# A change to a kernel

A Trainium2 kernel in Tile for eight cores. Each change is traced through the code before it is run; then its result is given, and at the end why.

## The inputs

From the reference program:

~~~python
D_MODEL = 2048
BATCH = 1
SEQ = 512
DEPTH = 1
HEAD_DIM = 128
SB_HEADS = 6
SB_WIDTH = SB_HEADS * HEAD_DIM
SC_GROUPS = 4
SC_WIDTH = SC_GROUPS * HEAD_DIM
GDN_HEADS = 6
GDN_WIDTH = GDN_HEADS * HEAD_DIM
D_MIX = SB_WIDTH + SC_WIDTH + GDN_WIDTH
SC_CONV = 3
GDN_CONV = 4
GDN_CHUNK = 64
SB_BLOCK = 128
D_FF = 4 * D_MODEL
RMS_EPS = 1e-6
L2_EPS = 1e-6
IN_DIM = 3 * SB_WIDTH + 3 * SC_WIDTH + 3 * GDN_WIDTH + GDN_WIDTH + 2 * GDN_HEADS
kernel_name = "hybrid_sb_conv_gdn_block"
_drawn_inputs = setup_float32
def setup_float32(seed: int = 0) -> dict:
    key = jax.random.key(0)
    ks = jax.random.split(key, 14)
    f32 = jnp.float32
    x = jax.random.normal(ks[0], (BATCH, SEQ, D_MODEL), f32)
    norm1_w = 1.0 + 0.02 * jax.random.normal(ks[1], (DEPTH, D_MODEL), f32)
    w_in = jax.random.normal(ks[2], (DEPTH, D_MODEL, IN_DIM), f32) * D_MODEL ** -0.5
    sc_conv_w = jax.random.normal(ks[3], (DEPTH, SC_CONV, SC_WIDTH), f32) * SC_CONV ** -0.5
    gdn_conv_w = jax.random.normal(ks[4], (DEPTH, GDN_CONV, 3 * GDN_WIDTH), f32) * GDN_CONV ** -0.5
    gdn_a_log = jnp.log(jax.random.uniform(ks[5], (DEPTH, GDN_HEADS), f32, 1.0, 16.0))
    dt = jnp.exp(jax.random.uniform(ks[6], (DEPTH, GDN_HEADS), f32, np.log(1e-3), np.log(1e-1)))
    gdn_dt_bias = dt + jnp.log(-jnp.expm1(-dt))
    gdn_norm_w = 1.0 + 0.02 * jax.random.normal(ks[7], (DEPTH, HEAD_DIM), f32)
    w_out = jax.random.normal(ks[8], (DEPTH, D_MIX, D_MODEL), f32) * D_MIX ** -0.5
    norm2_w = 1.0 + 0.02 * jax.random.normal(ks[9], (DEPTH, D_MODEL), f32)
    w_up = jax.random.normal(ks[10], (DEPTH, D_MODEL, D_FF), f32) * D_MODEL ** -0.5
    w_down = jax.random.normal(ks[11], (DEPTH, D_FF, D_MODEL), f32) * D_FF ** -0.5
    final_norm_w = 1.0 + 0.02 * jax.random.normal(ks[12], (D_MODEL,), f32)
    return {"x": x, "norm1_w": norm1_w, "w_in": w_in, "sc_conv_w": sc_conv_w,
            "gdn_conv_w": gdn_conv_w, "gdn_a_log": gdn_a_log, "gdn_dt_bias": gdn_dt_bias,
            "gdn_norm_w": gdn_norm_w, "w_out": w_out, "norm2_w": norm2_w, "w_up": w_up,
            "w_down": w_down, "final_norm_w": final_norm_w}
def setup_float32(seed=0):
    import zlib
    import numpy as np
    out = dict(_drawn_inputs(seed))
    spreads = {}
    factors = {'norm1_w': 2.745,
     'gdn_a_log': 3.216,
     'gdn_norm_w': 30.075,
     'norm2_w': 11.215,
     'final_norm_w': 8.488}
    for name, (base, spread) in spreads.items():
        noise = np.random.default_rng([zlib.crc32(name.encode()), seed]).standard_normal(out[name].shape)
        drawn = base * np.exp(spread * noise) if base else spread * noise
        out[name] = __import__('jax').numpy.asarray(drawn.astype(out[name].dtype))
    for name, factor in factors.items():
        out[name] = (out[name] * factor).astype(out[name].dtype)
    return out
def setup_inputs():
    return {k: jnp.asarray(v).astype(jnp.bfloat16) for k, v in setup_float32(0).items()}
~~~

## The kernel

This version passes the check below. Parts that the changes do not touch are left out, as marked.

~~~python
import numpy as np
import ml_dtypes
from concourse import mybir
import concourse.bass as bass
BF = mybir.dt.bfloat16
F32 = mybir.dt.float32
U16 = mybir.dt.uint16
ALU = mybir.AluOpType
ACT = mybir.ActivationFunctionType
GROUPS = [list(range(8))]
def input_shard_spec():
    ax = ("core_a", "core_b", "hbm")
    return {
        "w_out": (None, None, ax),
        "w_up": (None, None, ax),
        "w_down": (None, ax, None),
    }
def _consts():
    i = np.arange(128)
    r, c = i[:, None], i[None, :]
    mats = {}
    mats["ident"] = (r == c)
# ... lines 23 to 34 left out
def kernel(tc, ins, outs):
    E = mybir.EngineType
    with (
        tc.sbuf_pool(name="sb", bufs=1) as sb,
        tc.psum_pool(name="ps", bufs=8) as pp,
    ):
        with tc.manual_schedule(engines={E.SP, E.Pool, E.PE}):
            rest = _mixer(tc, ins, outs, sb, pp)
        with tc.manual_schedule(engines={E.PE, E.Activation, E.DVE, E.Pool, E.SP}):
            rest()
def _mixer(tc, ins, outs, sb, pp):
    nc = tc.nc
    why = "pid is in range(8), so the value is in range for every core"
    def within(v, lo, hi):
        return nc.s_assert_within(v, lo, hi, skip_runtime_bounds_check_because=why)
# ... lines 50 to 53 left out
    def psum(name, dt=F32):
        n = 512 if dt == F32 else 1024
        return pp.tile([128, n], dt, name=name, tag="ps")
    def bcast(dst, srct, **kw):
        with tc.collective(replica_groups=GROUPS, shared_outs=[dst], sems=1) as cc:
            inc = cc.remote_dma_broadcast_einops(dst, srct, remote_sem=cc.sems[0], **kw)
            cc.wait_inc(cc.sems[0], inc, acquire=[dst])
# ... lines 61 to 64 left out
    cm = sb.tile([128, nconst, 128], BF, name="cm")
    C = {n: cm[:, k, :] for k, n in enumerate(names)}
    ident = C["ident"]
    nc.sync.dma_start(out=cm[:, 0:3, :], in_=cview[:, 0:3, :])
    prow1 = sb.tile([16, 128], BF, name="prow1")
    xp = []
    for j in range(4):
        if j % 2 == 0:
            xt_ = sb.tile([128, 2, 4, 512], BF, name="x%d" % j, tag="A%d" % (j // 2))
        xp.append(xt_[:, j % 2])
    def load_x(j):
        nc.sync.dma_start(out=xp[j], in_=x[0, :, 512 * j:512 * j + 512].rearrange("(b p) c -> p b c", p=128))
    load_x(0)
    nc.sync.dma_start(out=prow1[:], in_=ins["norm1_w"][0, :].rearrange("(k p) -> k p", p=128))
    pid = nc.partition_id()
    isB = within(pid // 6, 0, 1)
# ... lines 81 to 84 left out
    wtok = sb.tile([128, 16, 130], BF, name="wtok", tag="wtok")
    wab = sb.tile([128, 16, 12], BF, name="wab")
    wt = [None] * 6
    for t in (1, 0, 4, 5, 2, 3):
        if t in (1, 4, 2):
            wpair = sb.tile([128, 2, 16, 128], BF, name="wp%d" % t, tag="wp%d" % {1: 0, 4: 1, 2: 2}[t])
        wt[t] = wpair[:, 0 if t in (1, 4, 2) else 1]
    def woff(t):
        return within(hh * 128 + offA[t] + isB * (offB[t] - 512 - offA[t]), 0, 6796)
    def load_w(dst, off, j, n=4):
        nc.sync.dma_start(out=dst[:, n * j:n * j + n, 0:128], in_=w_in[0, 128 * n * j:128 * n * (j + 1), bass.ds(off, 128)].rearrange("(k p) c -> p k c", p=128))
    tokoff = within(hh * 128 + 1536, 0, 6796)
    off1 = woff(1)
    load_w(wt[1], off1, 0)
    load_x(1)
    load_w(wtok, tokoff, 0)
    nc.sync.dma_start(out=wab[:], in_=w_in[0, :, 6912:6924].rearrange("(k p) c -> p k c", p=128))
    load_w(wt[1], off1, 1)
    load_x(2)
    load_w(wtok, tokoff, 1)
    load_w(wt[1], off1, 2)
    load_x(3)
    load_w(wtok, tokoff, 2)
    load_w(wt[1], off1, 3)
    load_w(wtok, tokoff, 3)
    for t in (0, 2, 4, 3, 5):
        off = woff(t)
        for j in range(2):
            load_w(wt[t], off, j, 8)
        if t == 0:
            nc.sync.dma_start(out=cm[:, 3:nconst, :], in_=cview[:, 3:nconst, :])
    xo = sb.tile([128, 4, 256], BF, name="xo")
    nc.sync.dma_start(out=xo[:], in_=x[0, :, bass.ds(pid * 256, 256)].rearrange("(b p) c -> p b c", p=128))
    wout = sb.tile([128, 16, 256], BF, name="wout")
    nc.sync.dma_start(out=wout[:], in_=ins["w_out"][0].rearrange("(k p) c -> p k c", p=128))
    fw8 = sb.tile([8, 256], BF, name="fw8")
    nc.sync.dma_start(out=fw8[:], in_=ins["final_norm_w"][:].rearrange("(c e) -> c e", e=256))
    wup = sb.tile([128, 16, 1024], BF, name="wup")
    for q in range(4):
        nc.sync.dma_start(out=wup[:, :, 256 * q:256 * q + 256], in_=ins["w_up"][0, :, 256 * q:256 * q + 256].rearrange("(k p) c -> p k c", p=128))
    hTt = [sb.tile([128, 8, 512], BF, name="hT%d" % u, tag="A%d" % (2 + u)) for u in range(2)]
    def hT(k):
        return hTt[k // 8][:, k % 8, :]
    NR = 12 + 6 + 1 + 2
    prow = sb.tile([NR, 128], BF, name="prow")
    gcw = ins["gdn_conv_w"]
    abp = sb.tile([128, 2], BF, name="abp")
    for t in (1, 0, 2):
        nc.gpsimd.dma_start(out=prow[4 * t:4 * t + 4, :], in_=gcw[0, :, bass.ds(hh * 128 + t * 768, 128)])
    nc.gpsimd.dma_start(out=abp[:, 0:1], in_=ins["gdn_a_log"][0:1, bass.ds(hh, 1)].to_broadcast((128, 1)))
    nc.gpsimd.dma_start(out=abp[:, 1:2], in_=ins["gdn_dt_bias"][0:1, bass.ds(hh, 1)].to_broadcast((128, 1)))
    for t in range(2):
        nc.gpsimd.dma_start(out=prow[12 + 3 * t:15 + 3 * t, :], in_=ins["sc_conv_w"][0, :, bass.ds(sg * 128 + t * 256, 128)])
    nc.gpsimd.dma_start(out=prow[18:19, :], in_=ins["gdn_norm_w"][:, :])
    nc.gpsimd.dma_start(out=prow[19:21, :], in_=ins["norm2_w"][0, bass.ds(pid * 256, 256)].rearrange("(k p) -> k p", p=128))
    def const_tile(shape, v, name, dt=F32, eng=nc.vector):
        t = sb.tile(shape, dt, name=name)
        eng.memset(t[:], v)
        return t
# ... lines 144 to 149 left out
    wz = sb.tile([128, 512], BF, name="wz", tag="h3")
    nc.vector.memset(wz[:], 0.0)
    c13 = const_tile([128, 128], 2.0 ** -13, "c13", BF)
    predi = sb.tile([128, 1], F32, name="predi")
    pm = sb.tile([128, 256], U16, name="pm")
    iot = sb.tile([128, 8], F32, name="iot")
# ... lines 156 to 160 left out
    for t in range(3):
        ut[t] = sb.tile([128, 515], BF, name="u%d" % t)
# ... lines 163 to 168 left out
    pc1 = sb.tile([128, 16], F32, name="pc1")
    nc.vector.tensor_copy(pc1[:], p1p[:, 0:16])
    st = sb.tile([128, 4, 4], F32, name="st")
    tps = []
    kps = []
    def stats(j):
        for tb in range(4):
            jq = sb.tile([128, 512], BF, name="jq", tag="f%d" % tb)
            if tb % 2 == 0:
                nc.scalar.activation(jq[:], xp[j][:, tb, :], ACT.Square, accum_out=st[:, tb, j:j + 1])
            else:
                nc.vector.scalar_tensor_tensor(jq[:], xp[j][:, tb, :], 1.0, xp[j][:, tb, :], ALU.mult, ALU.mult, accum_out=st[:, tb, j:j + 1])
    def xpose(j):
        for g in range(2):
            xtp = psum("xtp", BF)
            for kk in range(2):
                for tb in range(4):
                    nc.tensor.transpose(xtp[:, kk * 512 + tb * 128:kk * 512 + tb * 128 + 128], xp[j][:, tb, (2 * g + kk) * 128:(2 * g + kk + 1) * 128], ident)
            for kk in range(2):
                k = 4 * j + 2 * g + kk
                if kk == 0:
                    nc.vector.tensor_scalar(hT(k), xtp[:, kk * 512:(kk + 1) * 512], pc1[:, k:k + 1], None, ALU.mult)
                else:
                    nc.scalar.activation(hT(k), xtp[:, kk * 512:(kk + 1) * 512], ACT.Copy, scale=pc1[:, k:k + 1])
    def key(j):
        if j == 0:
            kps.append(psum("kps"))
        for k in range(4 * j, 4 * j + 4):
            nc.tensor.matmul(kps[0][:], wt[1][:, k, :], hT(k), start=(k == 0), stop=(k == 15))
    def tok(j):
        if j == 0:
            for i in range(2):
                nc.vector.tensor_copy(wtok[:, :, 128 + i:129 + i], wab[:, :, bass.ds(hh + 6 * i, 1)])
            tps.extend(psum("tps%d" % tb) for tb in range(4))
        for k in range(4 * j, 4 * j + 4):
            for tb in range(4):
                nc.tensor.matmul(tps[tb][:, 0:130], hT(k)[:, tb * 128:(tb + 1) * 128], wtok[:, k, :], start=(k == 0), stop=(k == 15))
    xpose(0)
    stats(0)
    key(0)
    xpose(1)
    stats(1)
    tok(0)
    key(1)
    xpose(2)
    stats(2)
    tok(1)
    key(2)
    stats(3)
    xpose(3)
    pcolp = psum("pcolp", BF)
    nc.tensor.transpose(pcolp[:, 0:NR], prow[:], ident[0:NR, 0:NR])
    pcol = sb.tile([128, NR], F32, name="pcol")
    nc.vector.tensor_copy(pcol[:], pcolp[:, 0:NR])
    tok(2)
    key(3)
    rsum = sb.tile([128, 4], F32, name="rsum")
    nc.vector.tensor_reduce(rsum[:], st[:], mybir.AxisListType.X, ALU.add)
    r1 = sb.tile([128, 4], F32, name="r1")
    nc.scalar.activation(r1[:], rsum[:], ACT.Ln, bias=e6[:], scale=1.0 / 2048)
    nc.scalar.activation(r1[:], r1[:], ACT.Exp, scale=-0.5)
    rhl = sb.tile([128, 2, 4], BF, name="rhl")
    nc.vector.tensor_copy(rhl[:, 0, :], r1[:])
    nc.vector.tensor_tensor(rhl[:, 1, :], r1[:], rhl[:, 0, :], ALU.subtract)
    rdg = []
    for u in range(2):
        rd = sb.tile([128, 4, 128], BF, name="rdg%d" % u, tag="h%d" % u)
        nc.vector.tensor_tensor(rd[:], ident.unsqueeze(1).to_broadcast((128, 4, 128)), rhl[:, u, :].unsqueeze(2).to_broadcast((128, 4, 128)), ALU.mult)
        rdg.append(rd)
    rbp = psum("rbp")
    for u in range(2):
        nc.tensor.matmul(rbp[:], ones[:], rdg[u][:].rearrange("p a b -> p (a b)"), start=(u == 0), stop=(u == 1))
    rbc = sb.tile([128, 512], F32, name="rbc")
    nc.scalar.copy(rbc[:], rbp[:])
    tok(3)
    diag = sb.tile([128, 12, 128], BF, name="diag")
    for k in (4, 5, 6, 7, 0, 1, 2, 3, 8, 9, 10, 11):
        eng = nc.vector if 4 <= k < 8 else nc.gpsimd
        eng.tensor_scalar(diag[:, k, :], ident, pcol[:, k:k + 1], None, ALU.mult)
    nea = sb.tile([128, 1], F32, name="nea")
    nc.scalar.activation(nea[:], abp[:, 0:1], ACT.Exp)
    dtb = sb.tile([128, 1], F32, name="dtb")
    nc.vector.tensor_copy(dtb[:], abp[:, 1:2])
    nc.vector.tensor_tensor(ut[1][:, 3:515], kps[0][:], rbc[:], ALU.mult)
    ab = sb.tile([128, 2, 4], F32, name="ab")
# ... lines 254 to 256 left out
    g1 = sb.tile([128, 4], F32, name="g1")
    nc.vector.tensor_scalar(g1[:], ab[:, 0, :], dtb[:, 0:1], 30.0, ALU.add, ALU.min)
    nc.scalar.activation(g1[:], g1[:], ACT.Exp)
    nc.scalar.activation(g1[:], g1[:], ACT.Ln, bias=one[:])
    gg = sb.tile([128, 4], F32, name="gg")
    nc.vector.scalar_tensor_tensor(gg[:], ab[:, 0, :], dtb[:, 0:1], g1[:], ALU.add, ALU.max)
    nc.vector.tensor_scalar(gg[:], gg[:], nea[:, 0:1], None, ALU.mult)
    ghl = sb.tile([128, 2, 4], BF, name="ghl")
    nc.vector.tensor_copy(ghl[:, 0, :], gg[:])
    nc.vector.tensor_tensor(ghl[:, 1, :], gg[:], ghl[:, 0, :], ALU.subtract)
    G = []
    for u in range(2):
        gt = sb.tile([128, 4, 128], BF, name="G%d" % u, tag="h%d" % u)
        nc.vector.tensor_tensor(
            gt[:], C["triu"].unsqueeze(1).to_broadcast((128, 4, 128)),
            ghl[:, u, :].unsqueeze(2).to_broadcast((128, 4, 128)), ALU.mult)
        G.append(gt)
    beta = sb.tile([128, 4], F32, name="beta")
    nc.scalar.activation(beta[:], ab[:, 1, :], ACT.Exp, scale=-1.0)
    sv = sb.tile([128, 4, 128], BF, name="sv")
    for tb in range(4):
        nc.scalar.activation(sv[:, tb, :], tps[tb][:, 0:128], ACT.Copy, scale=r1[:, tb:tb + 1])
    work = []
    def fill(n):
        for _ in range(min(n, len(work))):
            work.pop(0)()
    def queue_proj(t, done, h=None):
        box = []
        sl = slice(0, 512) if h is None else slice(h * 256, (h + 1) * 256)
        n = sl.stop - sl.start
        def mm(k):
            if k == 0:
                box.append(psum("proj%d" % t))
            nc.tensor.matmul(box[0][:, 0:n], wt[t][:, k, :], hT(k)[:, sl], start=(k == 0), stop=(k == 15))
            if k == 15:
                done(box[0], sl)
        for k in range(16):
            work.append(lambda k=k: mm(k))
    def conv(t):
        ps = psum("conv%d" % t)
        for i in range(4):
            nc.tensor.matmul(ps[:], diag[:, 4 * t + i, :], ut[t][:, i:i + 512], start=(i == 0), stop=(i == 3))
        return ps
    def sigmoid(src, name, n=512):
        e = sb.tile([128, n], F32, name=name, tag="acc")
        nc.scalar.activation(e[:], src, ACT.Exp, scale=-1.0)
        nc.vector.tensor_scalar(e[:], e[:], 1e30, None, ALU.min)
        nc.scalar.activation(e[:], e[:], ACT.Ln, bias=one[:])
        nc.scalar.activation(e[:], e[:], ACT.Exp, scale=-1.0)
        return e
    def silu(cp, dst, name):
        e = sigmoid(cp[:], "e" + name)
        nc.vector.tensor_tensor(dst, cp[:], e[:], ALU.mult)
    def evac_u(t):
        return lambda ps, sl: nc.vector.tensor_tensor(ut[t][:, 3:515], ps[:], rbc[:], ALU.mult)
    sq_ = sb.tile([128, 512], BF, name="sbq")
    sk_ = sb.tile([128, 512], BF, name="sbk")
    zraw = sb.tile([128, 512], BF, name="zraw")
    def evac_sq(ps, sl):
        nc.vector.scalar_tensor_tensor(sq_[:], ps[:], 128.0 ** -0.5, rbc[:], ALU.mult, ALU.mult)
    def evac_sk(ps, sl):
        nc.vector.tensor_tensor(sk_[:, sl], ps[:, 0:256], rbc[:, sl], ALU.mult)
        nc.vector.tensor_tensor(ysc[0][:, sl], accs[0][:, sl], sk_[:, sl], ALU.mult)
    def evac_z(ps, sl):
        nc.vector.tensor_tensor(zraw[:, sl], ps[:, 0:256], rbc[:, sl], ALU.mult)
        sz = sigmoid(zraw[:, sl], "ez", 256)
        nc.vector.scalar_tensor_tensor(zg[:, sl], zraw[:, sl], pcol[:, 18:19], sz[:], ALU.mult, ALU.mult)
        nc.vector.tensor_tensor(ysc[1][:, sl], accs[1][:, sl], zraw[:, sl], ALU.mult)
    ysc = [sb.tile([128, 512], BF, name="ysc%d" % j) for j in range(2)]
    accs = [None, None]
    zg = sb.tile([128, 512], BF, name="zg")
    queue_proj(0, evac_u(0))
    queue_proj(2, evac_u(2))
    queue_proj(4, evac_sq)
    fill(4)
    cp = conv(1)
    kT = sb.tile([128, 512], BF, name="kT")
    silu(cp, kT[:], "k")
    nc.vector.tensor_scalar(beta[:], beta[:], 1e30, 1.0, ALU.min, ALU.add)
    nc.vector.reciprocal(beta[:], beta[:])
    fill(7)
    dN = psum("dN")
    for c in range(4):
        for u in range(2):
            nc.tensor.matmul(dN[:, c * 128:(c + 1) * 128], G[u][:, c, :], C["sgt"], start=(u == 0), stop=(u == 1))
    Ds = sb.tile([128, 4, 128], BF, name="Ds", tag="h2")
# ... lines 343 to 350 left out
            nc.tensor.matmul(smp[:, 4 * n:4 * n + 4], m, ghl[:, u, :], start=(u == 0), stop=(u == 1))
    eg = sb.tile([128, 12], F32, name="eg")
    nc.scalar.activation(eg[:], smp[:, 0:12], ACT.Exp)
    fill(4)
    ksq = sb.tile([128, 512], BF, name="ksq", tag="ksq")
    nc.scalar.activation(ksq[:], kT[:], ACT.Square)
    kkp = psum("kkp")
# ... lines 358 to 362 left out
    ssk = sb.tile([128, 4], F32, name="ssk")
    nc.vector.tensor_scalar(ssk[:], ssp[:, 0:4], 1e-6, None, ALU.add)
    nrk2 = sb.tile([128, 4], F32, name="nrk2")
    nc.vector.reciprocal(nrk2[:], ssk[:])
    nc.vector.scalar_tensor_tensor(nrk2[:], nrk2[:], -1.0, beta[:], ALU.mult, ALU.mult)
    nM = sb.tile([128, 4, 128], BF, name="nM", tag="h3")
    for c in range(4):
        nc.vector.scalar_tensor_tensor(nM[:, c, :], kkp[:, c * 128:(c + 1) * 128], nrk2[:, c:c + 1], Ds[:, c, :], ALU.mult, ALU.mult)
    fill(4)
    DTi = sb.tile([128, 4, 128], BF, name="DTi")
    nc.scalar.activation(DTi[:].rearrange("p a b -> p (a b)"), dT[:], ACT.Exp)
    nc.gpsimd.tensor_tensor(DTi[:], DTi[:], C["triu"].unsqueeze(1).to_broadcast((128, 4, 128)), ALU.mult)
# ... lines 375 to 377 left out
    ebc = sb.tile([128, 512], BF, name="ebc")
    nc.scalar.activation(ebc[:], bcp[:], ACT.Exp)
    ktp = psum("ktp", BF)
    for c in range(4):
        nc.tensor.transpose(ktp[:, c * 128:(c + 1) * 128], kT[:, c * 128:(c + 1) * 128], ident)
    kbs = sb.tile([128, 4], F32, name="kbs")
    nkb = sb.tile([128, 4, 128], BF, name="nkb")
    kdc = sb.tile([128, 4, 128], BF, name="kdc")
    ktv = ktp[:, 0:512].rearrange("p (c d) -> p c d", c=4)
    fill(6)
    TT = [None, None]
    Tn = [None, None]
    qT = sb.tile([128, 512], BF, name="qT")
    qsq = sb.tile([128, 512], BF, name="qsq")
    qd = sb.tile([128, 512], BF, name="qd")
    AT = sb.tile([128, 4, 128], BF, name="AT")
    vT = sb.tile([128, 512], BF, name="vT", tag="ksq")
    vb = sb.tile([128, 4, 128], BF, name="vb")
    rk = sb.tile([128, 4], F32, name="rk")
    for s in (1, 2, 4, 8, 16, 32, 64):
        Rs = []
        for pr in range(2):
            rp = psum("rp")
            for c in range(2):
                sl = slice(c * 128, (c + 1) * 128)
                rhs = ident if s == 1 else TT[pr][:, c, :]
                nc.tensor.matmul(rp[:, sl], ident, ident, start=True, stop=False)
                nc.tensor.matmul(rp[:, sl], nM[:, 2 * pr + c, :], rhs, start=False, stop=True)
            R = sb.tile([128, 2, 128], BF, name="R_%d_%d" % (s, pr), tag="R%d" % pr, bufs=2)
            nc.vector.tensor_tensor(
                R[:], rp[:, 0:256].rearrange("p (c d) -> p c d", c=2),
                C["lv%d" % s].unsqueeze(1).to_broadcast((128, 2, 128)), ALU.mult)
            Rs.append(R)
            fill(1)
        if s == 1:
            nc.vector.tensor_tensor(kbs[:], nrk2[:], eg[:, 0:4], ALU.mult)
# ... lines 414 to 416 left out
        for pr in range(2):
            R = Rs[pr]
# ... lines 419 to 428 left out
            else:
                nt = sb.tile([128, 2, 128], BF, name="TT_%d_%d" % (s, pr), tag="TT%d" % pr, bufs=2)
                nc.scalar.copy(nt[:].rearrange("p a b -> p (a b)"), tp[:, 0:256])
                TT[pr] = nt
            if s < 64:
                nt2 = sb.tile([128, 2, 128], BF, name="T_%d_%d" % (s, pr), tag="T%d" % pr, bufs=2)
# ... lines 435 to 453 left out
        if s == 32:
            vtp = psum("vtp", BF)
            for c in range(4):
                nc.tensor.transpose(vtp[:, c * 128:(c + 1) * 128], vT[:, c * 128:(c + 1) * 128], ident)
            nc.vector.tensor_tensor(vb[:], vtp[:, 0:512].rearrange("p (c d) -> p c d", c=4), rk[:].unsqueeze(2).to_broadcast((128, 4, 128)), ALU.mult)
    fill(len(work))
    nWT = sb.tile([128, 4, 128], BF, name="nWT")
    for pr in range(2):
        wp = psum("wp")
        for c in range(2):
            nc.tensor.matmul(wp[:, c * 128:(c + 1) * 128], nkb[:, 2 * pr + c, :], TT[pr][:, c, :], start=True, stop=True)
        nc.scalar.copy(nWT[:, 2 * pr:2 * pr + 2, :].rearrange("p a b -> p (a b)"), wp[:, 0:256])
    def sc_acc(j, a0, a1):
        ch = sb.tile([128, 514], BF, name="ch%d" % j, tag="ch")
        nc.gpsimd.memset(ch[:, 0:2], 0.0)
        nc.gpsimd.tensor_tensor(ch[:, 2:514], a0, a1, ALU.mult)
        acc = sb.tile([128, 512], F32, name="acc%d" % j)
        tmp = sb.tile([128, 512], F32, name="tmp%d" % j, tag="tmp")
        scl = 128.0 ** 0.5 if j == 1 else 1.0
        nc.gpsimd.tensor_scalar(acc[:], ch[:, 0:512], pcol[:, 12 + 3 * j:13 + 3 * j], scl, ALU.mult, ALU.mult)
        for i in (1, 2):
            nc.gpsimd.tensor_scalar(tmp[:], ch[:, i:i + 512], pcol[:, 12 + 3 * j + i:13 + 3 * j + i], scl, ALU.mult, ALU.mult)
            nc.gpsimd.tensor_tensor(acc[:], acc[:], tmp[:], ALU.add)
        return acc
    accs[0] = sc_acc(0, ut[0][:, 3:515], ut[1][:, 3:515])
    accs[1] = sc_acc(1, sq_[:], ut[2][:, 3:515])
    for h in range(2):
        queue_proj(3, evac_z, h)
        queue_proj(5, evac_sk, h)
    BANKS = [(0, (0, 1)), (1, (0, 1)), (1, (2, 3))]
    zt, spt, wT = [], [], []
    def sb_z(bi):
        h, kbs_ = BANKS[bi]
        z = psum("z%d" % bi)
        zt.append(z)
        n = 0
        for i, kb in enumerate(kbs_):
            q0 = max(kb * 128, h * 256)
            w = (h + 1) * 256 - q0
            nc.tensor.matmul(z[:, n:n + w], sk_[:, kb * 128:(kb + 1) * 128], sq_[:, q0:q0 + w], start=(i == 0), stop=False, skip_group_check=True)
            if kb * 128 == q0:
                nc.tensor.matmul(z[:, n:n + 128], ident, C["mneg"], start=False, stop=False, skip_group_check=True)
            n += w
        t30 = sb.tile([128, 512], F32, name="t30_%d" % bi, tag=("e0", "e1", "acc")[bi])
        nc.vector.tensor_scalar(t30[:, 0:n], z[:, 0:n], 30.0, None, ALU.min)
        nc.scalar.activation(t30[:, 0:n], t30[:, 0:n], ACT.Exp)
        nc.scalar.activation(t30[:, 0:n], t30[:, 0:n], ACT.Ln, bias=one[:])
        sp_ = sb.tile([128, 512], BF, name="spt%d" % bi, tag="f%d" % bi)
        nc.vector.tensor_tensor(sp_[:, 0:n], z[:, 0:n], t30[:, 0:n], ALU.max)
        spt.append(sp_)
    def region(h, kb):
        bi = 0 if h == 0 else 1 + kb // 2
        q0 = max(kb * 128, h * 256)
        off = 0 if kb % 2 == 0 else 256
        return bi, off, q0, (h + 1) * 256 - q0
    def sb_sums(h):
        nk = 2 * h + 2
        for kb in range(nk):
            bi, off, q0, w = region(h, kb)
            for jb in range(kb, nk):
                bj, offj, qj, wj = region(h, jb)
                d = off + qj - q0
                nc.tensor.matmul(zt[bi][:, d:d + wj], C["ntri"] if jb == kb else nones[:], spt[bj][:, offj:offj + wj], start=False, stop=(jb == nk - 1), skip_group_check=True)
        for bi, (hb, kbs_) in enumerate(BANKS):
            if hb == h:
                n = 512 if kbs_ == (0, 1) and h == 1 else 384
                w_ = sb.tile([128, 512], BF, name="wT%d" % bi, tag="h%d" % bi)
                nc.scalar.activation(w_[:, 0:n], zt[bi][:, 0:n], ACT.Exp)
                wT.append(w_)
    ysend = [sb.tile([128, 2, 256], BF, name="ysend%d" % h) for h in range(2)]
    def sb_out(h):
        hsl = slice(h * 256, (h + 1) * 256)
        yp = psum("yp%d" % h)
        nk = 2 * h + 2
        for kb in range(nk):
            bi, off, q0, w = region(h, kb)
            nc.tensor.matmul(yp[:, 256 - w:256], sv[:, kb, :], wT[bi][:, off:off + w], start=(kb == 0), stop=(kb == nk - 1))
        nc.scalar.copy(ysend[h][:, 1, :], yp[:, 0:256])
        nc.vector.copy_predicated(ysend[h][:, 1, :], pm[:], ysc[0][:, hsl])
    st_ = {"S": None}
    def scan_a(c):
        pr, cc_ = c // 2, c % 2
        S = st_["S"]
        vnp = psum("vnp")
        st_["vnp"] = vnp
        nc.tensor.matmul(vnp[:, 0:128], TT[pr][:, cc_, :], vb[:, c, :], start=True, stop=(c == 0))
        if c > 0:
            nc.tensor.matmul(vnp[:, 0:128], nWT[:, c, :], S[:], start=False, stop=True)
        vn = sb.tile([128, 128], BF, name="vn%d" % c, tag="vn", bufs=2)
        nc.vector.tensor_copy(vn[:], vnp[:, 0:128])
        st_["vn"] = vn
    def scan_b(c):
        pr, cc_ = c // 2, c % 2
        S, vn, vnp = st_["S"], st_["vn"], st_["vnp"]
        if c < 3:
            nc.tensor.matmul(vnp[:, 128:256], kdc[:, c, :], vn[:], start=True, stop=True)
            Sn = sb.tile([128, 128], BF, name="S%d" % c, tag="S", bufs=2)
            if c == 0:
                nc.vector.tensor_copy(Sn[:], vnp[:, 128:256])
            else:
                nc.vector.scalar_tensor_tensor(Sn[:], S[:], eg[:, 8 + c:9 + c], vnp[:, 128:256], ALU.mult, ALU.add)
        if cc_ == 0:
            st_["op"] = psum("op")
        osl = st_["op"][:, cc_ * 128:(cc_ + 1) * 128]
        nc.tensor.matmul(osl, vn[:], AT[:, c, :], start=True, stop=(c == 0))
        if c > 0:
            nc.tensor.matmul(osl, S[:], qd[:, c * 128:(c + 1) * 128], start=False, stop=True)
        if c < 3:
            st_["S"] = Sn
    ozs = {}
    def norm_a(pr):
        hsl = slice(pr * 256, (pr + 1) * 256)
        op = st_["op"]
        osq = sb.tile([128, 256], BF, name="osq%d" % pr)
        nc.scalar.activation(osq[:], op[:, 0:256], ACT.Square)
        oz = sb.tile([128, 256], F32, name="oz%d" % pr, tag="oz%d" % pr)
        nc.vector.tensor_tensor(oz[:], op[:, 0:256], zg[:, hsl], ALU.mult)
        ozs[pr] = oz, osq
    def norm_b(pr):
        hsl = slice(pr * 256, (pr + 1) * 256)
        oz, osq = ozs[pr]
        mp = psum("mp")
        nc.tensor.matmul(mp[:, 0:256], c13[:], qsq[:, hsl], start=True, stop=False)
        nc.tensor.matmul(mp[:, 0:256], meanm[:], osq[:], start=False, stop=True)
        rr = sb.tile([128, 256], F32, name="rr%d" % pr, tag="rr%d" % pr)
        nc.scalar.activation(rr[:], mp[:, 0:256], ACT.Ln, bias=e10[:])
        nc.scalar.activation(rr[:], rr[:], ACT.Exp, scale=-0.5)
        nc.vector.tensor_tensor(ysend[pr][:, 0, :], oz[:], rr[:], ALU.mult)
        nc.vector.copy_predicated(ysend[pr][:, 0, :], pm[:], ysc[1][:, hsl])
    yT = []
    def send_y(h):
        yf = sb.tile([128, 8, 2, 256], BF, name="yT%d" % h, tag="yT%d" % h)
        bcast(yf[:], ysend[h][:], repeat="R p j t -> S p R j t")
        yT.append(yf)
    def dummy(n):
        d = psum("dummy")
        for _ in range(n):
            nc.tensor.matmul(d[:], ones[:], hTt[0][:, 0, :], start=True, stop=True)
    fill(4)
    scan_a(0)
    fill(6)
    scan_b(0)
    fill(6)
    scan_a(1)
    fill(8)
    scan_b(1)
    fill(8)
    sb_z(0)
    scan_a(2)
    norm_a(0)
    fill(12)
    scan_b(2)
    sb_sums(0)
    norm_b(0)
    fill(6)
    sb_out(0)
    fill(len(work))
    send_y(0)
    sb_z(1)
    sb_z(2)
    scan_a(3)
    scan_b(3)
    norm_a(1)
    norm_b(1)
    sb_sums(1)
    sb_out(1)
    send_y(1)
    dummy(8)
    def rest():
        x1T = []
        xr1 = []
        ops = {}
        for h in range(2):
            for m in range(2):
                ops[h, m] = psum("op%d%d" % (h, m))
        x1o = sb.tile([128, 4, 256], BF, name="x1o", tag="e0")
        for h in range(2):
            xs1 = sb.tile([128, 2, 256], BF, name="xs1_%d" % h)
            xr = sb.tile([128, 2, 256], BF, name="xr1_%d" % h, tag="f%d" % h)
            xr1.append(xr)
            for m in range(2):
                msl = slice(m * 128, (m + 1) * 128)
                ps = ops[h, m]
                for r in range(8):
                    for jj in range(2):
                        kb = r if jj == 1 else (10 + r if r < 6 else r + 2)
                        nc.tensor.matmul(ps[:, 0:256], wout[:, kb, msl], yT[h][:, r, jj, :], start=(r == 0 and jj == 0), stop=False)
                for b in range(2):
                    nc.tensor.matmul(ps[:, b * 128:(b + 1) * 128], xo[:, 2 * h + b, msl], ident, start=False, stop=(b == 1))
                nc.scalar.activation(xs1[:, m, :], ps[:, 0:256], ACT.Copy, scale=pcol[:, 19 + m:20 + m])
                nc.vector.tensor_copy(xr[:, m, :], ps[:, 0:256])
            xf = sb.tile([128, 8, 2, 256], BF, name="x1T%d" % h, tag="wp%d" % h)
            bcast(xf[:], xs1[:], repeat="R p j t -> S p R j t")
            x1T.append(xf)
        wdn = []
        for q in range(4):
            wd = sb.tile([128, 2, 2048], BF, name="wdn%d" % q, tag="A%d" % q)
            nc.sync.dma_start(out=wd[:], in_=ins["w_down"][0, 256 * q:256 * q + 256, :].rearrange("(k p) c -> p k c", p=128))
            wdn.append(wd)
        for h in range(2):
            xtp1 = psum("xtp1", BF)
            for b in range(2):
                for m in range(2):
                    nc.tensor.transpose(xtp1[:, b * 256 + m * 128:b * 256 + (m + 1) * 128], xr1[h][:, m, b * 128:(b + 1) * 128], ident)
            nc.vector.tensor_copy(x1o[:, 2 * h:2 * h + 2, :].rearrange("p a b -> p (a b)"), xtp1[:, 0:512])
        x1f = sb.tile([128, 4, 256], BF, name="x1f", tag="e1")
        bcast(x1f[:], x1o[:], rearrange="R (S a) t e -> S (a R) t e")
        fwp = psum("fwp")
        nc.tensor.matmul(fwp[:, 0:256], C["sel8"][0:8, :], fw8[:], start=True, stop=True)
        fw = sb.tile([128, 256], F32, name="fw")
        nc.scalar.copy(fw[:], fwp[:, 0:256])
        blk8f = sb.tile([128, 128], F32, name="blk8f")
        nc.vector.tensor_copy(blk8f[:], C["blk8"])
        act = [sb.tile([128, 8, 256], BF, name="act%d" % h) for h in range(2)]
        r2 = sb.tile([128, 4], F32, name="r2")
        s2 = sb.tile([128, 4], F32, name="s2")
        for h in range(2):
            for f in range(8):
                ps = psum("up")
                for k in range(16):
                    nc.tensor.matmul(ps[:, 0:256], wup[:, k, f * 128:(f + 1) * 128], x1T[h][:, k // 2, k % 2, :], start=(k == 0), stop=(k == 15))
                rl = sb.tile([128, 256], F32, name="rl", tag=("oz0", "oz1", "rr0")[f % 3])
                nc.scalar.activation(rl[:], ps[:, 0:256], ACT.Relu)
                nc.vector.tensor_tensor(act[h][:, f, :], rl[:], rl[:], ALU.mult)
                if h == 1 and f == 2:
                    for b in range(4):
                        jk = sb.tile([128, 256], BF, name="jk", tag="jk", bufs=2)
                        nc.scalar.activation(jk[:], x1f[:, b, :], ACT.Square, accum_out=s2[:, b:b + 1])
                if h == 1 and f == 4:
                    s2p = psum("s2p")
                    nc.tensor.matmul(s2p[:, 0:4], blk8f[:], s2[:], start=True, stop=True)
                    nc.vector.tensor_scalar(r2[:], s2p[:, 0:4], 1.0 / 2048, 1e-6, ALU.mult, ALU.add)
                    nc.vector.reciprocal(r2[:], r2[:])
        rcvs = {}
        def down(b):
            last = b == 3
            part = sb.tile([128, 2, 8, 128] if last else [128, 2048], BF, name="part%d" % b, tag=("wp2", "yT0")[b % 2])
            rcv = sb.tile([128, 2, 8, 128] if last else [128, 8, 256], BF, name="rcv%d" % b, tag=("yT1", "wp0")[b % 2])
            rcvs[b] = rcv
            for n in range(4):
                ps = psum("dn")
                for f in range(8):
                    wv = wdn[f // 2][:, f % 2, :]
                    if last:
                        mv = wv.rearrange("p (c u e) -> p c u e", c=8, u=2)[:, (n % 2) * 4:(n % 2) * 4 + 4, n // 2, :]
                    else:
                        mv = wv[:, n * 512:(n + 1) * 512]
                    nc.tensor.matmul(ps[:], act[b // 2][:, f, (b % 2) * 128:(b % 2) * 128 + 128], mv, start=(f == 0), stop=(f == 7))
                    if f == 7 and b > 0 and n == 1:
                        fin_a(b - 1)
                    if f == 3 and b > 0 and n == 3:
                        fin_b(b - 1)
                dst = part[:, n // 2, (n % 2) * 4:(n % 2) * 4 + 4, :].rearrange("p c e -> p (c e)") if last else part[:, n * 512:(n + 1) * 512]
                if n % 2 == 0:
                    nc.vector.tensor_copy(dst, ps[:])
                else:
                    nc.scalar.copy(dst, ps[:])
                if last and n % 2 == 1:
                    bcast(rcv[:, n // 2], part[:, n // 2], rearrange="R (S a) c e -> S (a c) R e")
            if b > 0:
                send_out(b - 1)
            if not last:
                bcast(rcv[:], part[:], rearrange="R (S a) (c e) -> S (a c) R e", sizes={"e": 256})
        fins = {}
        def fin_a(b):
            last = b == 3
            rcv = rcvs[b]
            x2 = sb.tile([128, 256], F32, name="x2", tag="x2", bufs=2)
            if last:
                fp = psum("fp")
                for u in range(2):
                    usl = slice(u * 128, (u + 1) * 128)
                    for r in range(8):
                        nc.tensor.matmul(fp[:, usl], ident, rcv[:, u, r, :], start=(r == 0), stop=(r == 7))
                    nc.vector.scalar_tensor_tensor(x2[:, usl], fp[:, usl], r2[:, b:b + 1], x1f[:, b, usl], ALU.mult, ALU.add)
            else:
                fs = sb.tile([128, 256], F32, name="fs", tag="rr1")
                nc.vector.tensor_reduce(fs[:], rcv[:].rearrange("p r e -> p e r"), mybir.AxisListType.X, ALU.add)
                nc.vector.scalar_tensor_tensor(x2[:], fs[:], r2[:, b:b + 1], x1f[:, b, :], ALU.mult, ALU.add)
            ss = sb.tile([128, 1], F32, name="ss", tag="ss", bufs=2)
            jk2 = sb.tile([128, 256], BF, name="jk2", tag="jk", bufs=2)
            nc.scalar.activation(jk2[:], x2[:], ACT.Square, accum_out=ss[:])
            fins[b] = x2, ss
        def fin_b(b):
            x2, ss = fins[b]
            fsp = psum("fsp")
            nc.tensor.matmul(fsp[:, 0:1], blk8f[:], ss[:], start=True, stop=True)
            rf = sb.tile([128, 1], F32, name="rf", tag="rf", bufs=2)
            nc.scalar.activation(rf[:], fsp[:, 0:1], ACT.Ln, bias=e6[:], scale=1.0 / 2048)
            nc.scalar.activation(rf[:], rf[:], ACT.Exp, scale=-0.5)
            of = sb.tile([128, 256], BF, name="of", tag="of", bufs=2)
            nc.vector.scalar_tensor_tensor(of[:], x2[:], rf[:, 0:1], fw[:], ALU.mult, ALU.mult)
            fins[b] = of
        def send_out(b):
            of = fins[b]
            oall = sb.tile([128, 8, 256], BF, name="oall%d" % b, tag=("oal", "wtok")[b % 2])
            bcast(oall[:], of[:], repeat="R p e -> S p R e")
            nc.sync.dma_start(
                out=out[0, b * 128:(b + 1) * 128, :].rearrange("t d -> (t d)").rearrange("(r p e) -> p r e", r=8, p=128),
                in_=oall[:])
# ... lines 754 to 756 left out
        fin_b(3)
        send_out(3)
    return rest
~~~

## The check

Each version is built for the chip and then run in the instruction-level simulator with its race detector on. The run must end, and the outputs must be finite and agree with the reference within bounds. A version can fail by a data race, a semaphore race, a deadlock, NaN or inf, wrong values, a read of memory that it has not written, or a refusal by the build. The simulator fills memory that was never written with NaN and refuses most reads of bytes that still belong to an earlier tile. Tile gives a tile its slot at its first write; tiles of one tag take their slots in the order in which the code first writes them, while other ready work may be reordered; a deadlock over slots is found when the kernel is built.

## Change 1, to the kernel above

~~~diff
--- before.py
+++ after.py
@@ -85,10 +85,10 @@
     wtok = sb.tile([128, 16, 130], BF, name="wtok", tag="wtok")
     wab = sb.tile([128, 16, 12], BF, name="wab")
     wt = [None] * 6
-    for t in (1, 0, 4, 5, 2, 3):
-        if t in (1, 4, 2):
-            wpair = sb.tile([128, 2, 16, 128], BF, name="wp%d" % t, tag="wp%d" % {1: 0, 4: 1, 2: 2}[t])
-        wt[t] = wpair[:, 0 if t in (1, 4, 2) else 1]
+    for t in (1, 0, 2, 4, 3, 5):
+        if t in (1, 2, 3):
+            wpair = sb.tile([128, 2, 16, 128], BF, name="wp%d" % t, tag="wp%d" % (t - 1))
+        wt[t] = wpair[:, 0 if t in (1, 2, 3) else 1]
     def woff(t):
         return within(hh * 128 + offA[t] + isB * (offB[t] - 512 - offA[t]), 0, 6796)
     def load_w(dst, off, j, n=4):
@@ -97,17 +97,17 @@
     off1 = woff(1)
     load_w(wt[1], off1, 0)
     load_x(1)
+    load_w(wt[1], off1, 1)
+    load_x(2)
+    load_w(wt[1], off1, 2)
     load_w(wtok, tokoff, 0)
     nc.sync.dma_start(out=wab[:], in_=w_in[0, :, 6912:6924].rearrange("(k p) c -> p k c", p=128))
-    load_w(wt[1], off1, 1)
-    load_x(2)
     load_w(wtok, tokoff, 1)
-    load_w(wt[1], off1, 2)
     load_x(3)
+    load_w(wt[1], off1, 3)
     load_w(wtok, tokoff, 2)
-    load_w(wt[1], off1, 3)
     load_w(wtok, tokoff, 3)
-    for t in (0, 2, 4, 3, 5):
+    for t in (0, 2, 4, 5, 3):
         off = woff(t)
         for j in range(2):
             load_w(wt[t], off, j, 8)
@@ -115,7 +115,7 @@
             nc.sync.dma_start(out=cm[:, 3:nconst, :], in_=cview[:, 3:nconst, :])
     xo = sb.tile([128, 4, 256], BF, name="xo")
     nc.sync.dma_start(out=xo[:], in_=x[0, :, bass.ds(pid * 256, 256)].rearrange("(b p) c -> p b c", p=128))
-    wout = sb.tile([128, 16, 256], BF, name="wout")
+    wout = sb.tile([128, 16, 256], BF, name="wout", tag="wout")
     nc.sync.dma_start(out=wout[:], in_=ins["w_out"][0].rearrange("(k p) c -> p k c", p=128))
     fw8 = sb.tile([8, 256], BF, name="fw8")
     nc.sync.dma_start(out=fw8[:], in_=ins["final_norm_w"][:].rearrange("(c e) -> c e", e=256))
@@ -208,12 +208,12 @@
     key(0)
     xpose(1)
     stats(1)
-    tok(0)
     key(1)
     xpose(2)
     stats(2)
+    key(2)
+    tok(0)
     tok(1)
-    key(2)
     stats(3)
     xpose(3)
     pcolp = psum("pcolp", BF)
@@ -221,6 +221,7 @@
     pcol = sb.tile([128, NR], F32, name="pcol")
     nc.vector.tensor_copy(pcol[:], pcolp[:, 0:NR])
     tok(2)
+    tok(3)
     key(3)
     rsum = sb.tile([128, 4], F32, name="rsum")
     nc.vector.tensor_reduce(rsum[:], st[:], mybir.AxisListType.X, ALU.add)
@@ -240,7 +241,6 @@
         nc.tensor.matmul(rbp[:], ones[:], rdg[u][:].rearrange("p a b -> p (a b)"), start=(u == 0), stop=(u == 1))
     rbc = sb.tile([128, 512], F32, name="rbc")
     nc.scalar.copy(rbc[:], rbp[:])
-    tok(3)
     diag = sb.tile([128, 12, 128], BF, name="diag")
     for k in (4, 5, 6, 7, 0, 1, 2, 3, 8, 9, 10, 11):
         eng = nc.vector if 4 <= k < 8 else nc.gpsimd
@@ -334,7 +334,7 @@
     silu(cp, kT[:], "k")
     nc.vector.tensor_scalar(beta[:], beta[:], 1e30, 1.0, ALU.min, ALU.add)
     nc.vector.reciprocal(beta[:], beta[:])
-    fill(7)
+    fill(6)
     dN = psum("dN")
     for c in range(4):
         for u in range(2):
@@ -351,7 +351,7 @@
             nc.tensor.matmul(smp[:, 4 * n:4 * n + 4], m, ghl[:, u, :], start=(u == 0), stop=(u == 1))
     eg = sb.tile([128, 12], F32, name="eg")
     nc.scalar.activation(eg[:], smp[:, 0:12], ACT.Exp)
-    fill(4)
+    fill(3)
     ksq = sb.tile([128, 512], BF, name="ksq", tag="ksq")
     nc.scalar.activation(ksq[:], kT[:], ACT.Square)
     kkp = psum("kkp")
@@ -368,7 +368,7 @@
     nM = sb.tile([128, 4, 128], BF, name="nM", tag="h3")
     for c in range(4):
         nc.vector.scalar_tensor_tensor(nM[:, c, :], kkp[:, c * 128:(c + 1) * 128], nrk2[:, c:c + 1], Ds[:, c, :], ALU.mult, ALU.mult)
-    fill(4)
+    fill(3)
     DTi = sb.tile([128, 4, 128], BF, name="DTi")
     nc.scalar.activation(DTi[:].rearrange("p a b -> p (a b)"), dT[:], ACT.Exp)
     nc.gpsimd.tensor_tensor(DTi[:], DTi[:], C["triu"].unsqueeze(1).to_broadcast((128, 4, 128)), ALU.mult)
@@ -384,7 +384,7 @@
     nkb = sb.tile([128, 4, 128], BF, name="nkb")
     kdc = sb.tile([128, 4, 128], BF, name="kdc")
     ktv = ktp[:, 0:512].rearrange("p (c d) -> p c d", c=4)
-    fill(6)
+    fill(4)
     TT = [None, None]
     Tn = [None, None]
     qT = sb.tile([128, 512], BF, name="qT")
@@ -478,8 +478,8 @@
     accs[0] = sc_acc(0, ut[0][:, 3:515], ut[1][:, 3:515])
     accs[1] = sc_acc(1, sq_[:], ut[2][:, 3:515])
     for h in range(2):
+        queue_proj(5, evac_sk, h)
         queue_proj(3, evac_z, h)
-        queue_proj(5, evac_sk, h)
     BANKS = [(0, (0, 1)), (1, (0, 1)), (1, (2, 3))]
     zt, spt, wT = [], [], []
     def sb_z(bi):
@@ -589,23 +589,45 @@
         d = psum("dummy")
         for _ in range(n):
             nc.tensor.matmul(d[:], ones[:], hTt[0][:, 0, :], start=True, stop=True)
+    wdn = []
+    for q in range(4):
+        wd = sb.tile([128, 2, 2048], BF, name="wdn%d" % q, tag=("A0", "A1", "wp0", "wp1")[q])
+        nc.sync.dma_start(out=wd[:], in_=ins["w_down"][0, 256 * q:256 * q + 256, :].rearrange("(k p) c -> p k c", p=128))
+        wdn.append(wd)
+    ops = {}
+    def out_proj(h, m):
+        msl = slice(m * 128, (m + 1) * 128)
+        ps = psum("op%d%d" % (h, m))
+        for r in range(8):
+            for jj in range(2):
+                kb = r if jj == 1 else (10 + r if r < 6 else r + 2)
+                nc.tensor.matmul(ps[:, 0:256], wout[:, kb, msl], yT[h][:, r, jj, :], start=(r == 0 and jj == 0), stop=False)
+        for b in range(2):
+            nc.tensor.matmul(ps[:, b * 128:(b + 1) * 128], xo[:, 2 * h + b, msl], ident, start=False, stop=(b == 1))
+        if m == 0:
+            xs1 = sb.tile([128, 2, 256], BF, name="xs1_%d" % h)
+            xr = sb.tile([128, 2, 256], BF, name="xr1_%d" % h, tag=("f0", "f1")[h])
+            ops[h] = xs1, xr
+        xs1, xr = ops[h]
+        nc.scalar.activation(xs1[:, m, :], ps[:, 0:256], ACT.Copy, scale=pcol[:, 19 + m:20 + m])
+        nc.vector.tensor_copy(xr[:, m, :], ps[:, 0:256])
     fill(4)
     scan_a(0)
     fill(6)
     scan_b(0)
     fill(6)
     scan_a(1)
-    fill(8)
+    fill(6)
+    sb_z(0)
     scan_b(1)
-    fill(8)
-    sb_z(0)
+    fill(10)
     scan_a(2)
     norm_a(0)
-    fill(12)
+    fill(6)
+    sb_sums(0)
     scan_b(2)
-    sb_sums(0)
     norm_b(0)
-    fill(6)
+    fill(8)
     sb_out(0)
     fill(len(work))
     send_y(0)
@@ -616,45 +638,25 @@
     norm_a(1)
     norm_b(1)
     sb_sums(1)
+    out_proj(0, 0)
     sb_out(1)
     send_y(1)
-    dummy(8)
+    out_proj(0, 1)
     def rest():
         x1T = []
-        xr1 = []
-        ops = {}
-        for h in range(2):
-            for m in range(2):
-                ops[h, m] = psum("op%d%d" % (h, m))
         x1o = sb.tile([128, 4, 256], BF, name="x1o", tag="e0")
         for h in range(2):
-            xs1 = sb.tile([128, 2, 256], BF, name="xs1_%d" % h)
-            xr = sb.tile([128, 2, 256], BF, name="xr1_%d" % h, tag="f%d" % h)
-            xr1.append(xr)
-            for m in range(2):
-                msl = slice(m * 128, (m + 1) * 128)
-                ps = ops[h, m]
-                for r in range(8):
-                    for jj in range(2):
-                        kb = r if jj == 1 else (10 + r if r < 6 else r + 2)
-                        nc.tensor.matmul(ps[:, 0:256], wout[:, kb, msl], yT[h][:, r, jj, :], start=(r == 0 and jj == 0), stop=False)
-                for b in range(2):
-                    nc.tensor.matmul(ps[:, b * 128:(b + 1) * 128], xo[:, 2 * h + b, msl], ident, start=False, stop=(b == 1))
-                nc.scalar.activation(xs1[:, m, :], ps[:, 0:256], ACT.Copy, scale=pcol[:, 19 + m:20 + m])
-                nc.vector.tensor_copy(xr[:, m, :], ps[:, 0:256])
-            xf = sb.tile([128, 8, 2, 256], BF, name="x1T%d" % h, tag="wp%d" % h)
-            bcast(xf[:], xs1[:], repeat="R p j t -> S p R j t")
+            if h == 1:
+                out_proj(1, 0)
+                out_proj(1, 1)
+            xf = sb.tile([128, 8, 2, 256], BF, name="x1T%d" % h, tag="A%d" % (2 + h))
+            bcast(xf[:], ops[h][0][:], repeat="R p j t -> S p R j t")
             x1T.append(xf)
-        wdn = []
-        for q in range(4):
-            wd = sb.tile([128, 2, 2048], BF, name="wdn%d" % q, tag="A%d" % q)
-            nc.sync.dma_start(out=wd[:], in_=ins["w_down"][0, 256 * q:256 * q + 256, :].rearrange("(k p) c -> p k c", p=128))
-            wdn.append(wd)
         for h in range(2):
             xtp1 = psum("xtp1", BF)
             for b in range(2):
                 for m in range(2):
-                    nc.tensor.transpose(xtp1[:, b * 256 + m * 128:b * 256 + (m + 1) * 128], xr1[h][:, m, b * 128:(b + 1) * 128], ident)
+                    nc.tensor.transpose(xtp1[:, b * 256 + m * 128:b * 256 + (m + 1) * 128], ops[h][1][:, m, b * 128:(b + 1) * 128], ident)
             nc.vector.tensor_copy(x1o[:, 2 * h:2 * h + 2, :].rearrange("p a b -> p (a b)"), xtp1[:, 0:512])
         x1f = sb.tile([128, 4, 256], BF, name="x1f", tag="e1")
         bcast(x1f[:], x1o[:], rearrange="R (S a) t e -> S (a R) t e")
@@ -688,7 +690,7 @@
         def down(b):
             last = b == 3
             part = sb.tile([128, 2, 8, 128] if last else [128, 2048], BF, name="part%d" % b, tag=("wp2", "yT0")[b % 2])
-            rcv = sb.tile([128, 2, 8, 128] if last else [128, 8, 256], BF, name="rcv%d" % b, tag=("yT1", "wp0")[b % 2])
+            rcv = sb.tile([128, 2, 8, 128] if last else [128, 8, 256], BF, name="rcv%d" % b, tag=("yT1", "wout")[b % 2])
             rcvs[b] = rcv
             for n in range(4):
                 ps = psum("dn")
@@ -699,19 +701,19 @@
                     else:
                         mv = wv[:, n * 512:(n + 1) * 512]
                     nc.tensor.matmul(ps[:], act[b // 2][:, f, (b % 2) * 128:(b % 2) * 128 + 128], mv, start=(f == 0), stop=(f == 7))
-                    if f == 7 and b > 0 and n == 1:
+                    if f == 5 and b > 0 and n == 1:
                         fin_a(b - 1)
-                    if f == 3 and b > 0 and n == 3:
+                    if f == 3 and b > 0 and n == 2:
                         fin_b(b - 1)
                 dst = part[:, n // 2, (n % 2) * 4:(n % 2) * 4 + 4, :].rearrange("p c e -> p (c e)") if last else part[:, n * 512:(n + 1) * 512]
                 if n % 2 == 0:
                     nc.vector.tensor_copy(dst, ps[:])
                 else:
                     nc.scalar.copy(dst, ps[:])
+                if b > 0 and n == 2:
+                    send_out(b - 1)
                 if last and n % 2 == 1:
                     bcast(rcv[:, n // 2], part[:, n // 2], rearrange="R (S a) c e -> S (a c) R e")
-            if b > 0:
-                send_out(b - 1)
             if not last:
                 bcast(rcv[:], part[:], rearrange="R (S a) (c e) -> S (a c) R e", sizes={"e": 256})
         fins = {}
@@ -719,17 +721,18 @@
             last = b == 3
             rcv = rcvs[b]
             x2 = sb.tile([128, 256], F32, name="x2", tag="x2", bufs=2)
-            if last:
-                fp = psum("fp")
-                for u in range(2):
-                    usl = slice(u * 128, (u + 1) * 128)
+            fp = psum("fp")
+            for u in range(2):
+                usl = slice(u * 128, (u + 1) * 128)
+                if u == 0 or last:
                     for r in range(8):
-                        nc.tensor.matmul(fp[:, usl], ident, rcv[:, u, r, :], start=(r == 0), stop=(r == 7))
-                    nc.vector.scalar_tensor_tensor(x2[:, usl], fp[:, usl], r2[:, b:b + 1], x1f[:, b, usl], ALU.mult, ALU.add)
-            else:
-                fs = sb.tile([128, 256], F32, name="fs", tag="rr1")
-                nc.vector.tensor_reduce(fs[:], rcv[:].rearrange("p r e -> p e r"), mybir.AxisListType.X, ALU.add)
-                nc.vector.scalar_tensor_tensor(x2[:], fs[:], r2[:, b:b + 1], x1f[:, b, :], ALU.mult, ALU.add)
+                        nc.tensor.matmul(fp[:, usl], ident, rcv[:, u, r, :] if last else rcv[:, r, usl], start=(r == 0), stop=(r == 7))
+                    src = fp[:, usl]
+                else:
+                    fs = sb.tile([128, 128], F32, name="fs", tag="rr1")
+                    nc.vector.tensor_reduce(fs[:], rcv[:, :, usl].rearrange("p r e -> p e r"), mybir.AxisListType.X, ALU.add)
+                    src = fs[:]
+                nc.vector.scalar_tensor_tensor(x2[:, usl], src, r2[:, b:b + 1], x1f[:, b, usl], ALU.mult, ALU.add)
             ss = sb.tile([128, 1], F32, name="ss", tag="ss", bufs=2)
             jk2 = sb.tile([128, 256], BF, name="jk2", tag="jk", bufs=2)
             nc.scalar.activation(jk2[:], x2[:], ACT.Square, accum_out=ss[:])
~~~

### Trace

1. Hunks in order.
   - `wt` pairing: (1,0) in wp0, (2,4) in wp1, (3,5) in wp2.
   - SP loads: x, `wt[1]` and `wtok` pieces reordered; t=5 before t=3.
   - `wout` has its own tag written out.
   - `tok`/`key` calls reordered.
   - Four `fill` counts cut: 7→6, 4→3, 4→3, 6→4.
   - Projection 5 queued before 3.
   - `wdn` loads move into `_mixer`, tags A0, A1, wp0, wp1; `out_proj` replaces the loop in `rest`.
   - Scan and `fill` interleave changed; `dummy(8)` removed.
   - `x1T` moves to tags A2/A3; odd `rcv` to tag wout.
   - `fin_a`, `fin_b`, `send_out` called earlier in `down`.
   - `fin_a`: half of the sum goes through PE for b<3.

2. Are all weight pieces loaded? `wt[1]` gets j=0,1,2,3, each `n*j:n*j+n` with n=4, so rows 0..15; `wtok` gets the same four. t in (0,2,4,5,3) gets j=0,1 with n=8. With t=1, all six weights are written, each into its own half: `0 if t in (1, 2, 3) else 1` gives 0→wp0[1], 4→wp1[1], 5→wp2[1]. `cm[:, 3:nconst]` still follows t==0.

3. Accumulation order of `tok` and `key`. tok runs 0,1,2,3 and key 0,1,2,3. `start=(k == 0)` and `stop=(k == 15)` fall on the first and last trip of each. The PSUM page says the first flag clears a whole bank on its quadrants; each `tps` and `kps` is a separate bank, so none clears another. tok(0) follows xpose(2) and needs hT(0..3), written by xpose(0). Live banks at the peak: kps, four tps, two xtp or pcolp/rbp, which is at most 8, and xtp evacuation depends only on `pc1`. xpose(3) and pcolp are evacuated without needing a later PE result. This places no slot cycle.

4. The `fill` counts. Projections 0, 2, 4 queue 48 items; 0 ends at 16, 2 at 32, 4 at 48. Printed fills before the s loop were 4+7+4+4+6=25 and are now 4+6+3+3+4=20. The printed fills of the s loop add two a trip: after s=1, 22; s=8, 28; s=16, 30; s=32, 32. By the printed fills alone, the 32nd item came before at s=8, pr 0; now it comes at s=32, pr 1. Question: is `ut[2]` read by a conv before it is written? The conv of t=2 that feeds `vT` is in left-out lines, as are any fills there; the printed bound is only that `vT` is read at `if s == 32`, after that trip's fills reach 32. Projection 0 is done at 16, before the loop. For projection 2, the printed lines allow a conv in trip s=32 and would not support one at s=16 or earlier without hidden fills. This stays open and is not decided by guess.

5. The second queue: 64 items, order 5h0 (1–16), 3h0 (17–32), 5h1 (33–48), 3h1 (49–64). Fills: 4, 6, 6, 6 give 22 before `sb_z(0)`. It reads `sk_[:, 0:256]`, written by `evac_sk` at item 16. Then fill(10) gives 32, and `norm_a(0)` reads `zg[:, 0:256]`, written by `evac_z` at item 32 exactly. `norm_b(0)` reads `ysc[1]` half 0, also at item 32. `sb_out(0)` reads `ysc[0]` half 0 from item 16. fill(6) gives 38, fill(8) 46, and `fill(len(work))` drains the rest before `sb_z(2)`, which needs half 1 of `sk_`. The margin at norm_a is zero items, but the item is included.

6. Scan state. `sb_z(0)` sits between scan_a(1) and scan_b(1) and does not touch `st_`. norm_a(0) still reads `st_["op"]` before scan_b(2) replaces it. norm_b(0) uses `ozs[0]`. Live banks near here: op of pair 0, z0, one or two projection banks, vnp1, vnp2. Under 8. Later: z1, z2, vnp3, the second op, mp, op00, then yp1. Also within 8.

7. `wdn` into A0, A1, wp0, wp1. Sizes: 2·2048·2=8192 bytes; xt_ 2·4·512·2=8192; wpair 2·16·128·2=8192. The x readers are `stats` and `xpose`, all traced earlier. wp0 and wp1 hold weights 0, 1, 2, 4, whose last matmuls come by `fill(len(work))` ahead of nWT. The remaining queue reads only 3 and 5, in wp2. So the release of each slot depends on earlier PE instructions. On SP the next later printed DMAs are the output stores, so nothing needed by those matmuls sits behind a waiting wdn load.

8. `x1T` into A2/A3: 8·2·256·2=8192, same as hTt. Last hT reads are projections 3 and 5, drained before send_y(0); `dummy`, which read `hTt[0]`, is no longer called. The broadcast names `shared_outs=[dst]` and `acquire=[dst]` as for the former slot.

9. `out_proj`. out_proj(0,0) comes after sb_sums(1) on PE and reads `yT[0]`, broadcast by send_y(0), whose inputs ysend[0] depend on sb_out(0) and norm_b(0), both earlier. No core needs another's out_proj to send yT0, so the wait is not circular. xr0 takes f0, whose spt0 is last read in sb_sums(0); for h=1, `region` gives bi 1 or 2, so spt0 is not reread. xr1 takes f1, spt1 last read in sb_sums(1), and is created in rest. `ops[h]` holds (xs1, xr); rest uses `ops[h][0]` and `ops[h][1]`, both filled for m=0,1. The open group has `start` only at r=0, jj=0 and its `stop` at b=1.

10. `rcv1`, `rcv3` in wout: 8·256·2=4096 against 8192. wout's last read is out_proj(1,1), before any `down`. rcv3 waits for fin_a(1), which runs in down(2). rcv0 and rcv2 share yT1: fin_a(0) runs in down(1). part0/part2 in wp2 follow projections 3 and 5; part1/part3 in yT0 follow out_proj(0,1).

11. `down` order. For b=1: n=1, f=5 calls fin_a(0); PE meets the fp matmuls inside an open dn group, in another bank. They wait for rcv0, sent at the end of down(0) by every core, whose part copies precede. n=2, f=3 calls fin_b(0); after the n=2 copy send_out(0) reads `fins[0]`, now `of`. For b=3: n=1 sends half 0, then send_out(2), then n=3 sends half 1; the order is the same on all cores. oall tiles alternate oal and wtok (16·130·2=4160 ≥ 4096). x2, ss, of have two buffers and at most two generations overlap.

12. `fin_a` operands. For b<3, u=0: `rcv[:, r, usl]` is [128,128] bf16, ident stationary, eight matmuls into fp[:, 0:128], start r=0, stop r=7. u=1: fs [128,128] in tag rr1, reduced over r. The final op has one PSUM input and one SBUF tensor, plus the r2 scalar; the PSUM page allows one PSUM tensor input on VectorE. Both halves of x2 are written before Square reads it. For b=3, the u=1 group starts in the bank whose u=0 half is already complete; its first flag clears bits, not data, as the PSUM page states.

13. Weighing. The printed lines show no certain fault. The riskiest printed access is norm_a(0)'s `zg[:, 0:256]`, closed by 4+6+6+6+10=32. The open item is step 4: a hidden conv of t=2 ahead of item 32 would read unwritten `ut[2]`. That would be met first, as a read of unwritten memory, but it rests on unseen lines. The forecast is a pass, with that reservation.

Verdict before the run: it passes the check (chance of passing: 70 in 100).

### Result

The version passed the check.

## Why change 1 passed

A near version read memory that it had not written, or went out of bounds:

~~~text
concourse.bass_interp.WorkerFailure: Worker process crashed during simulation: 1 (exit code 1), 2 (exit code 1), 3 (exit code 1), 4 (exit code 1), 5 (exit code 1), 6 (exit code 1), 7 (exit code 1), 8 (exit code 1)
Worker 1 raised RuntimeError: Attempt to read data for sbuf tensor zg_491 (id: 78) accessed memory that's uninitialized
(The other workers' errors are in this exception's `raised`, and on stderr.)
~~~

From that version to this one:

~~~diff
--- before.py
+++ after.py
@@ -621,5 +621,5 @@
     sb_z(0)
     scan_b(1)
-    fill(8)
+    fill(10)
     scan_a(2)
     norm_a(0)
~~~

The place where this version could most easily have broken is `norm_a(0)`, which reads `zg[:, hsl]` for columns 0 to 255. That half is written only by `evac_z`, which runs when item k = 15 of `queue_proj(3, evac_z, h)` is popped for h = 0.

The change queues `queue_proj(5, evac_sk, h)` first, so projection 5 takes items 1–16 and projection 3 takes items 17–32. The fills before the read are 4 + 6 + 6 + 6 = 22 and then `fill(10)`, which makes 32. Item 32 runs `done`, so the write of `zg` is issued before the read.

The near version has `fill(8)` there and reaches only 30. Items 31 and 32 are still queued when `norm_a(0)` is written, so no earlier instruction writes that half. Its message, "sbuf tensor zg_491 ... accessed memory that's uninitialized", names this tile, and the single differing line is that fill.

The rule comes from the code and the message: the queue is a Python list emptied by count, and Tile cannot order a read after a write that is only created later. `ysc[1]` half 0, read by `norm_b(0)`, also comes from item 32. It is read after a further `fill(6)`.

On a chip. No chip run of this version is shown, and a pass in the simulator leaves that open.

The trace in hindsight. The forecast was right. Step 5 decided it: 4 + 6 + 6 + 6 + 10 = 32, exactly the item that writes `zg` half 0, with a margin of zero items. The near version at 30 confirms that count. One sentence of step 12 is too broad: for b < 3 and u = 1 the final op reads `fs`, so both of its tensor inputs are in SBUF and none is in PSUM; the outcome does not turn on it. 

Step 4 left open whether a conv reads `ut[2]` before projection 2 reaches its last item. Its printed count of 20 before the loop holds, but the conv stands in left-out lines, so the step could not close. The passing run settles that doubt for the simulator: no unwritten `ut[2]` was read.

To carry over. When a change reorders projections in a counted work queue or retunes its `fill` counts, add up the items popped before each consumer and compare the sum with the item whose callback writes what it reads.
